# A change to a kernel

A Trainium2 kernel in raw Bass. Each change is traced through the code before it is run; then its result is given, and at the end why.

## The inputs

From the reference program:

~~~python
D_MODEL = 1024
BATCH = 1
SEQ = 1024
DEPTH = 1
CTX_LEN = 256
GRID_W = 64
N_MOD = 6
EPS = 1e-6
GLA_HEADS = 4
GLA_DK = 64
GLA_DV = 128
GLA_LR = 16
GLA_TAU = 16.0
GLA_CHUNK = 64
ML_HEADS = 4
ML_DH = 128
ML_CHUNK = 64
CONV_K = 3
N_GROUPS = 4
EXP_PER_GROUP = 8
N_EXPERTS = N_GROUPS * EXP_PER_GROUP
TOP_K = 2
D_EXPERT = 512
MOE_BLOCK = 128
GLA_QK_W = GLA_HEADS * GLA_DK
GLA_V_W = GLA_HEADS * GLA_DV
ML_W = ML_HEADS * ML_DH
MIX_W = GLA_V_W + ML_W
IN_SPLITS = (GLA_QK_W, GLA_QK_W, GLA_V_W, GLA_V_W, 2 * GLA_LR, 2 * ML_W, ML_W, ML_W, 2 * ML_HEADS, 2 * ML_HEADS)
IN_W = sum(IN_SPLITS)
MIX_WIDTH = 512
N_BRANCH = 4
MLA_HEADS = 8
QK_NOPE = 64
QK_ROPE = 32
V_HEAD = 64
Q_LORA = 384
KV_LORA = 256
ROPE_THETA = 10000.0
Q_BLOCK = 128
POOL_WINDOWS = (2, 4, 8, 16)
POOL_GROUP = MIX_WIDTH // 4
SSD_HEADS = 8
SSD_HEADDIM = 64
SSD_GROUPS = 2
SSD_STATE = 64
SSD_CHUNK = 128
CONV_WIDTH = 4
SSD_XBC = SSD_HEADS * SSD_HEADDIM + 2 * SSD_GROUPS * SSD_STATE
LRU_BLOCKS = 8
def setup_inputs(seed=0):
    out = dict(first_inputs(seed))
    for name, value in second_inputs(seed + 1).items():
        if name != "x":
            out[name + "_2"] = value
    return out
def setup_inputs(seed=0):
    import zlib
    import numpy as np
    out = dict(_drawn_inputs(seed))
    spreads = {}
    factors = {'ml_conv_b': 8.0,
     'ml_i_b': 8.0,
     'ml_norm_g': 3.014,
     'router_group_b': 3.49,
     'router_expert_b': 4.253,
     'q_norm_2': 8.0,
     'kv_norm_2': 8.0,
     'ssd_conv_b_2': 48.168,
     'ssd_d_2': 39.336,
     'lru_conv_b_2': 12.986,
     'lru_b_a_2': 200.0,
     'lru_b_i_2': 64.0,
     'g_ple_2': 200.0,
     'pool_scale_2': 5.961,
     'ssd_dt_bias_2': 64.0,
     'ssd_a_log_2': 8.0,
     'ssd_norm_2': 8.0,
     'lru_w_a_2': 2.925,
     'g_mlp_2': 3.628}
    for name, (base, spread) in spreads.items():
        noise = np.random.default_rng([zlib.crc32(name.encode()), seed]).standard_normal(out[name].shape)
        drawn = base * np.exp(spread * noise) if base else spread * noise
        out[name] = __import__('jax').numpy.asarray(drawn.astype(out[name].dtype))
    for name, factor in factors.items():
        out[name] = (out[name] * factor).astype(out[name].dtype)
    return out
~~~

## The kernel

This version passes the check below. Parts that the changes do not touch are left out, as marked.

~~~python
import math
from contextlib import ExitStack
import numpy as np
import concourse.bass as bass
from concourse import mybir
F32 = mybir.dt.float32
I32 = mybir.dt.int32
F32R = mybir.dt.float32r
U32 = mybir.dt.uint32
ALU = mybir.AluOpType
ACT = mybir.ActivationFunctionType
AX = mybir.AxisListType
P = 128
D = 1024
KD = D // P
SEQ, CTX = 1024, 256
TOT = CTX + SEQ
EPS = 1e-6
CH = 128
NCC, NCX = CTX // CH, SEQ // CH
NCH = NCC + NCX
GRID_W = 64
NEG = -1e30
BANK = 512
NE, NG, EG, DE = 32, 4, 8, 512
SLOT = 128
ALIGN = 256
NBLK = SEQ * 2 // SLOT + NE
class Stage:
    def __init__(self, nc, name, align=ALIGN):
        self.nc, self.name, self.stack, self.used, self.align = nc, name, ExitStack(), [], align
# ... lines 32 to 38 left out
    def sb(self, name, shape, dt=F32):
        return self.stack.enter_context(self.nc.sbuf_tensor(f"{self.name}_{name}", shape, dt, align_bytes=self.align if dt == F32R else 32))
    def ps(self, name, shape=(P, BANK)):
        return self.stack.enter_context(self.nc.psum_tensor(f"{self.name}_{name}", list(shape), F32))
    def sem(self, name):
        self.used.append(self.nc.alloc_semaphore(f"{self.name}_{name}"))
        return self.used[-1]
    def sems(self, name, n):
        return [self.sem(f"{name}{i}") for i in range(n)]
class Steps:
    def __init__(self, eng, sem, n=0):
        self.eng, self.sem, self.n = eng, sem, n
    def then(self, ins):
        ins.then_inc(self.sem, 1)
        self.n = self.n + 1
        self.eng.wait_ge(self.sem, self.n)
# ... lines 55 to 72 left out
        self.raw = [s.sb(f"raw{j}", [P, size]) for j in range(2)]
        self.high = [s.sb(f"high{j}", [P, size], F32R) for j in range(2)]
        self.low = [s.sb(f"low{j}", [P, size], F32R) for j in range(2)]
        self.one, self.filled = s.sb("one", [P, 1]), s.sem("filled")
        self.w_in, self.rounded, self.split, self.used = s.sems("w_in", 2), s.sem("rounded"), s.sems("split", 2), s.sems("used", 2)
# ... lines 78 to 102 left out
class Head:
    NT, SLABS, RING = 2 * KD, 4, 4
# ... lines 105 to 114 left out
        self.gain, self.shift = q.sb("gain", [P, 3, KD]), q.sb("shift", [P, 2, KD])
        self.pm, self.ps, self.slab = banks[0], banks[1:4], banks[4:8]
        self.x_in, self.w_in = s.sems("h_x_in", 3), s.sems("h_w_in", self.RING)
# ... lines 118 to 120 left out
        self.moved, self.turned = s.sem("h_moved"), s.sem("h_turned")
# ... lines 122 to 147 left out
        S = self.nc.scalar
# ... lines 149 to 216 left out
        V, st = self.nc.vector, Steps(dve, self.own)
        gain, shift, mod = self.gain, self.shift, self.mod
        def gather(i):
            a, m = self.ARRIVALS[i]
            for k in range(1, KD):
                dve.wait_ge(self.squared, i * KD + k + 1)
                if k > 1:
                    dve.wait_ge(self.gathered, i * (KD - 1) + k - 1)
                V.tensor_tensor(self.acc[:, a:a + m], self.acc[:, a:a + m], self.sq[k % 2][:, 0:m], ALU.add).then_inc(self.gathered, 1)
# ... lines 226 to 280 left out
class Inputs:
    def __init__(self, nc, s, A, R, hh, hl, banks):
        self.nc, self.A, self.R, self.h, self.banks = nc, A, R, (hh, hl), banks
# ... lines 284 to 286 left out
        self.raw, self.high, self.low = ([s.sb(f"{n}{j}", [P, D], dt) for j in range(2)] for n, dt in (("raw", F32), ("high", F32R), ("low", F32R)))
        self.one, self.ob = s.sb("one", [P, 1]), [s.sb(f"ob{j}", [P, BANK]) for j in range(3)]
        self.filled, self.begun, self.taken, self.rounded, self.turned, self.placed = (
            s.sem("z_" + n) for n in ("filled", "begun", "taken", "rounded", "turned", "placed"))
        self.w_in, self.split, self.used, self.stored = s.sems("w_in", 2), s.sems("split", 2), s.sems("used", 2), s.sems("z_stored", 3)
# ... lines 292 to 299 left out
        self.slot = {i: x % 3 for x, i in enumerate(sorted(self.rows + self.out))}
# ... lines 301 to 364 left out
    def rest(self, i):
        return self.A["ada_w"][Head.SLABS + i // 4][:, i % 4 * D:(i % 4 + 1) * D]
    def modulate(self, dve, count):
        for i in range(self.quarters, min(self.quarters + count, N_REST)):
            s = i // 4
            raw = self.spare_in(dve, "quarter", i)
# ... lines 371 to 398 left out
        S = self.nc.scalar
# ... lines 400 to 437 left out
class Embedding:
    UNITS = 2 * KD
    def __init__(self, nc, s, A, R, Z, hs, mem):
        self.nc, self.A, self.R, self.Z = nc, A, R, Z
        self.high, self.low = ([hs[:, x, k, 0:D] for k in range(4)] for x in range(2))
        self.rounded, self.split, self.made, self.taken = (s.sem("e_" + n) for n in ("rounded", "split", "made", "taken"))
# ... lines 444 to 450 left out
    def round(self, act):
        self.Z.arrived(act, len(self.Z.pieces) - 1)
        for i in range(4):
            raw = self.Z.spare_in(act, "part", i)
            self.nc.scalar.activation(self.high[i], raw[:], ACT.Copy).then_inc(self.rounded, 1)
    def halve(self, dve):
        for i in range(4):
            raw = self.Z.spare_in(dve, "part", i)
            dve.wait_ge(self.rounded, i + 1)
            self.nc.vector.tensor_tensor(self.low[i], raw[:], self.high[i].bitcast(F32), ALU.subtract).then_inc(self.split, 1)
    def multiply(self, pe, count):
        for m in range(self.multiplied, min(self.multiplied + count, self.UNITS)):
# ... lines 463 to 468 left out
            cut = slice(c * BANK, (c + 1) * BANK)
# ... lines 470 to 491 left out
class GridConv:
    TILES, QUERIES, ROWS = 8, 4, SEQ // GRID_W
    def __init__(self, nc, s, q, A, R, w, b):
        self.nc, self.A, self.R, self.w, self.b = nc, A, R, w, b
# ... lines 496 to 517 left out
        V, j, rows = self.nc.vector, n % 2, self.ROWS
        st = Steps(dve, self.own, self.steps)
# ... lines 520 to 535 left out
    def gate(self, act, n):
        act.wait_ge(self.summed, n + 1)
        cut = slice(0 if n >= self.QUERIES else CTX, TOT)
# ... lines 539 to 541 left out
class Linear:
# ... lines 543 to 547 left out
        self.nc, self.A, self.R, self.Z, self.pa, self.pk, self.pst, self.C = nc, A, R, Z, pa, pk, pst, C
# ... lines 549 to 579 left out
    def gates_vector(self, dve, C):
        V, st = self.nc.vector, Steps(dve, self.own)
# ... lines 582 to 586 left out
        for n in range(4):
# ... lines 588 to 605 left out
            first, rest = (slice(0, NCC), slice(NCC, NCH)) if d == 0 else (slice(NCC - 1, None, -1), slice(NCH - 1, NCC - 1, -1))
# ... lines 607 to 621 left out
        S, u = self.nc.scalar, self.u
# ... lines 623 to 627 left out
        S, g, u, f = self.nc.scalar, self.g, self.u, self.f
# ... lines 629 to 682 left out
        V = self.nc.vector
        st = Steps(dve, self.own, self.done + 3 * n)
# ... lines 685 to 726 left out
class Memory:
    W = ML_D + 1
    def __init__(self, nc, s, q, A, R, Z, banks, C, earlier):
        self.nc, self.A, self.R, self.Z, self.C, self.earlier = nc, A, R, Z, C, earlier
        self.X, self.Q, self.EQ, self.EX = banks[0:4:2], banks[1:4:2], banks[4], banks[5]
        self.banks = [banks[0], banks[1], banks[4]]
# ... lines 733 to 746 left out
        (self.zeroed, self.got, self.exped, self.rows, self.turned, self.own, self.read, self.k_in, self.queries_in, self.start, self.o_done, self.den_read, self.stepped, self.updated) = (
            s.sem("m_" + n) for n in ("zeroed", "got", "exped", "rows", "turned", "own", "read", "k_in", "queries_in", "start", "o_done", "den_read", "stepped", "updated"))
# ... lines 749 to 764 left out
        V, st = self.nc.vector, Steps(dve, self.own)
# ... lines 766 to 796 left out
        mend, before, kd = self.mend, self.mbefore, self.kd
# ... lines 798 to 808 left out
        S = self.nc.scalar
# ... lines 810 to 818 left out
        S = self.nc.scalar
# ... lines 820 to 850 left out
    def late(self, n, d):
# ... lines 852 to 913 left out
        S, i = self.nc.scalar, n - NCC
# ... lines 915 to 947 left out
    def vector(self, dve):
        V, H, W = self.nc.vector, ML_H, self.W
        heads = lambda x: x.rearrange("p (h t) -> p h t", h=H)
        three = lambda x: x[:, 0:3 * W].rearrange("p (h t) -> p h t", t=W)
        both = lambda x: x[:, 0:2 * W].rearrange("p (d t) -> p d t", t=W)
# ... lines 953 to 957 left out
        st = Steps(dve, self.own, self.steps)
# ... lines 959 to 963 left out
                V.tensor_tensor(self.arg[d][:], self.inter[d][i % 2][:], self.C["cut"][:, d].unsqueeze(1).broadcast_to([P, H, CH]), ALU.add).then_inc(self.masked[d], 1)
# ... lines 965 to 1022 left out
def first_scans(nc, A, R, mod, C):
    with Stage(nc, "zs", align=P) as s:
# ... lines 1025 to 1036 left out
        turned = [pst[:, 0], pst[:, 1]]
        lin_v = lin.v[:].rearrange("p c (h e) -> p c h e", h=GLA_H)
        with nc.Block() as block:
            @block.sync
            def _(sp):
# ... lines 1042 to 1069 left out
            def _(pool):
# ... lines 1071 to 1075 left out
            def _(pe):
# ... lines 1077 to 1104 left out
            def _(act):
# ... lines 1106 to 1147 left out
            def _(dve):
# ... lines 1149 to 1161 left out
class Bridge:
    H, NO, NW, NB, NT, NU = 8, 4, 3, 2, 3, 2 * KD
    def __init__(self, nc, A, R, C):
        self.nc, self.A, self.R, self.C, self.mod = nc, A, R, C, C["mod"]
    def overlay(self, t):
        self.out = [t.sb(f"out{j}", [P, 2, D]) for j in range(self.NO)]
# ... lines 1168 to 1195 stand in the diff
        self.w, self.rb = s.sb("w", [P, KD, NG + NE]), s.sb("rb", [P, NG + NE])
        self.gn, self.gain, self.rc, self.ss = s.sb("gn", [P, KD]), s.sb("gain", [P, 2, KD]), s.sb("rc", [P, NCX]), s.sb("ss", [P, NCX, self.H])
        self.ids, self.first, self.tokf = s.sb("ids", [P, NE]), s.sb("first", [P, NG]), s.sb("tokf", [P, NCX])
        self.bids, self.slot, self.sloti = s.sb("bids", [P, NBLK + 2]), s.sb("slot", [P, P]), s.sb("sloti", [P, P], I32)
        self.pt = [s.ps(f"pt{j}", [P, 2, BANK]) for j in range(2)]
        self.banks, self.lb, self.sm = [s.ps(f"b{j}") for j in range(self.NB)], s.ps("lb"), s.ps("sm")
        self.o_in, self.gate_in, self.w_in, self.x1_in, self.x1_out, self.row_out = (
            s.sems(n, k) for n, k in (("o_in", NCX), ("gate_in", 2), ("w_in", 2), ("x1_in", self.NT), ("x1_out", self.NT), ("row_out", 2)))
        (self.gn_in, self.g_in, self.added, self.squared, self.reduced, self.meant, self.rooted, self.inverted, self.normed, self.turned, self.silu,
         self.gained, self.gained_too, self.gated, self.rounded, self.left, self.w_high, self.split, self.used, self.x1_done, self.x1_sq, self.x1_gained,
         self.gathered, self.spread, self.shifted, self.biased, self.bias_read, self.logits, self.lt_done, self.summed, self.x_meant, self.x_rooted, self.x_inverted,
         self.l_turned, self.l_done, self.r_turned, self.r_moved, self.r_shifted, self.own, self.chosen, self.parted, self.soft, self.counted, self.noted, self.marked, self.listed,
         self.idx_out) = (s.sem(n) for n in (
# ... lines 1209 to 1217 left out
        A, R = self.A, self.R
# ... lines 1219 to 1281 left out
    def gpsimd(self, pool):
# ... lines 1283 to 1314 left out
        for b in range(2):
            pool.wait_ge(self.idx_out, b + 1)
            G.indirect_dma_start(out=self.rows_in[b][:], out_offset=None, in_=self.R["h2rows"],
                                 in_offset=bass.IndirectOffsetOnAxis(ap=self.idx[:, b:b + 1], axis=0)).then_inc(self.x_in[b], 16)
    def tensor(self, pe):
        T, C, mod = self.nc.tensor, self.C, self.mod
# ... lines 1321 to 1328 left out
        def unit(u):
# ... lines 1330 to 1336 left out
            cut, j = self.half(u // KD), u % self.NW
# ... lines 1338 to 1376 left out
        def count():
            pe.wait_ge(self.x1_done, self.NU - 1)
# ... lines 1379 to 1381 left out
            T.matmul(pos[:, 0:n], C["earlier"][:], flat(self.both), start=True, stop=False)
            T.matmul(pos[:, 0:n], C["ones"][:], flat(self.cum), start=False, stop=True).then_inc(self.counted, 1)
            pe.wait_ge(self.lt_done, 2)
            T.matmul(self.lb[:, 0:NE], C["ones"][:], self.cum[:, NCX - 1, :], start=True, stop=False)
            T.matmul(self.lb[:, 0:NE], C["ones"][:], self.both[:, NCX - 1, :], start=False, stop=True).then_inc(self.counted, 1)
        def listing(b):
            pe.wait_ge(self.marked, b + 1)
# ... lines 1389 to 1395 stand in the diff
        pe.wait_ge(self.g_in, 80)
        for k in range(KD):
            mm = T.matmul(self.banks[1][:, 0:E], mod[:, 3 * KD + k, 0:1].broadcast_to([P, P]), self.w[:, k, :], start=k == 0, stop=k == KD - 1)
        mm.then_inc(self.biased, 1)
# ... lines 1400 to 1423 left out
        rows(4)
        rows(5)
        rows(6)
        rows(7)
# ... lines 1428 to 1433 stand in the diff
            act.wait_ge(self.added, c + 1)
            S.activation(self.out[c % self.NO][:, 1], self.out[c % self.NO][:, 0], ACT.Square).then_inc(self.squared, 1)
        def gates(c, x):
            act.wait_ge(self.gate_in[x], 16 * (c + 1))
            S.activation(self.gate[:, 4 * x:4 * x + 4], self.gate[:, 4 * x:4 * x + 4], (ACT.Silu, ACT.Sigmoid)[x]).then_inc(self.silu, 1)
        def gains(c):
            act.wait_ge(self.gn_in, 16)
            act.wait_ge(self.silu, 2 * c + 2)
# ... lines 1442 to 1446 left out
        def round_(c):
            act.wait_ge(self.gated, c + 1)
            S.activation(self.mixh[:, :, c * CH:(c + 1) * CH], self.t[c % 2][:], ACT.Copy).then_inc(self.rounded, 1)
        def high(u):
            act.wait_ge(self.w_in[u % 2], 16 * (u // 2 + 1))
            if u >= self.NW:
                act.wait_ge(self.used, u - self.NW + 1)
            S.activation(self.wh[u % self.NW][:], self.wraw[u % 2][:], ACT.Copy).then_inc(self.w_high, 1)
# ... lines 1455 to 1539 left out
        for x in range(2):
            S.activation(self.shift[:, x * BANK:(x + 1) * BANK], self.pt[0][:, x], ACT.Copy).then_inc(self.shifted, 1)
# ... lines 1542 to 1556 left out
        taken(14)
        rows(3)
        taken(15)
        logits(1)
# ... lines 1561 to 1566 stand in the diff
        st = Steps(dve, self.own)
        heads = lambda x: x.rearrange("p (h e) -> p h e", h=H)
        def prologue():
            dve.wait_ge(self.g_in, 80)
            st.then(V.tensor_scalar(self.gain[:, 1, :], mod[:, 4 * KD:5 * KD, 0], 1.0, None, ALU.add))
            st.then(V.tensor_tensor(self.gain[:, 0, :], self.gain[:, 0, :], self.gain[:, 1, :], ALU.mult))
            st.then(V.tensor_scalar(self.first[:], self.ids[:, 0:NG], -1.0, float(NG), ALU.mult, ALU.add))
            dve.wait_ge(self.noted, 2)
            st.then(V.tensor_copy(self.tokf[:], self.tok[:, :, 0]))
            st.then(V.tensor_copy(self.slot[:], self.sloti[:]))
        def bias():
            dve.wait_ge(self.biased, 1)
            V.tensor_tensor(self.rb[:], self.banks[1][:, 0:NG + NE], self.rb[:], ALU.add).then_inc(self.bias_read, 1)
# ... lines 1580 to 1588 left out
        def norm(c):
# ... lines 1590 to 1592 left out
            V.tensor_tensor(heads(self.out[c % self.NO][:, 1]), heads(self.out[c % self.NO][:, 0]), self.ss[:, c].unsqueeze(2).broadcast_to([P, H, CH]), ALU.mult).then_inc(self.normed, 1)
        def gate(c):
# ... lines 1595 to 1597 left out
            if c >= 2:
                dve.wait_ge(self.left, c - 1)
            V.tensor_tensor(self.t[c % 2][:], self.pt[c % 2][:].rearrange("p b (n t) -> p (b n) t", t=CH), self.gate[:, :, c % 4 * CH:(c % 4 + 1) * CH], ALU.mult).then_inc(self.gated, 1)
        def low(c):
            at = slice(c * CH, (c + 1) * CH)
            dve.wait_ge(self.rounded, c + 1)
# ... lines 1604 to 1609 left out
        def gather(u):
            dve.wait_ge(self.x1_sq, u + 1)
            n = self.sums_up_to(u)
            if n > 1:
                dve.wait_ge(self.gathered, n - 1)
            V.tensor_tensor(self.acc[:], self.acc[:], self.sqx[:], ALU.add).then_inc(self.gathered, 1)
# ... lines 1616 to 1628 left out
        def choose(c):
            s = slice(4 * c, 4 * c + 4)
            gl, el = self.L[:, s, 0:NG], self.L[:, s, NG:NG + NE]
            oh, key, em, gm = self.oh[:, s], self.key[:, s], self.em[:, s], self.gm[:, s]
# ... lines 1633 to 1640 left out
            V.tensor_tensor(groups(em), groups(el), every(oh), ALU.mult).then_inc(self.own, 1)
# ... lines 1642 to 1655 left out
        def cumulate(c):
# ... lines 1657 to 1663 left out
            V.tensor_tensor(self.cum[:, last], self.cum[:, last - 1], self.both[:, last - 1], ALU.add).then_inc(self.chosen, 1)
        def soften(c):
            s = slice(4 * c, 4 * c + 4)
            V.tensor_tensor(self.e5[:, s, NG], self.top[:, s, 1], self.top[:, s, 0], ALU.subtract).then_inc(self.parted, 1)
            V.tensor_tensor(self.e5[:, s, 0:NG], self.L[:, s, 0:NG], self.gm[:, s].unsqueeze(2).broadcast_to([P, 4, NG]), ALU.subtract).then_inc(self.parted, 1)
        def weigh(c):
            s, wt = slice(4 * c, 4 * c + 4), self.C["wt"]
            dve.wait_ge(self.soft, c + 1)
            st.then(V.tensor_reduce(self.gs[:, s], self.e5[:, s, 0:NG], AX.X, ALU.add))
            st.then(V.tensor_scalar(self.t8[:, s], self.e5[:, s, NG], 1.0, None, ALU.add))
            st.then(V.tensor_tensor(self.gs[:, s], self.gs[:, s], self.t8[:, s], ALU.mult))
            st.then(V.reciprocal(wt[:, s, 0], self.gs[:, s]))
            st.then(V.tensor_tensor(wt[:, s, 1], wt[:, s, 0], self.e5[:, s, NG], ALU.mult))
        def mark():
# ... lines 1678 to 1691 stand in the diff
            nb, ends = self.nb, self.ends
            dve.wait_ge(self.counted, 2)
            V.memset(self.one[:], 1.0).then_inc(self.own, 1)
            st.n += 1
            st.then(V.tensor_scalar(nb[:], self.lb[:, 0:NE], 1.0 / SLOT, 0.5 - 0.5 / SLOT, ALU.mult, ALU.add))
# ... lines 1697 to 1700 left out
            st.then(V.scalar_tensor_tensor(self.base[:], self.before[:].unsqueeze(1).broadcast_to([P, NCX, NE]), float(SLOT), pos, ALU.mult, ALU.add))
# ... lines 1702 to 1706 left out
        def blocks():
            ends, bids, evens = self.ends, self.bids, self.evens
            st.then(V.scalar_tensor_tensor(evens[:], bids[:], 2.0, ends[:, NE - 1:NE].broadcast_to([P, NBLK + 2]), ALU.mult, ALU.is_lt))
            st.then(V.tensor_reduce(self.before[:, 0:1], evens[:], AX.X, ALU.add))
            st.then(V.tensor_copy(self.pairs[:], self.before[:, 0:1]))
            st.then(V.tensor_tensor(self.le[:], bids[:].unsqueeze(2).broadcast_to([P, NBLK + 2, NE]),
                                    ends[:].unsqueeze(1).broadcast_to([P, NBLK + 2, NE]), ALU.is_ge))
            st.then(V.tensor_reduce(bids[:], self.le[:], AX.X, ALU.add))
            st.then(V.tensor_scalar(bids[:], bids[:], float(NE - 1), None, ALU.min))
            st.then(V.tensor_copy(self.owner[:], bids[:]))
# ... lines 1717 to 1768 left out
        dve.wait_ge(self.left, NCX)
# ... lines 1770 to 1789 left out
        gather(13)
        x1(15)
        gather(14)
        gather(15)
        mean(1)
        logits(1)
        choose(1)
        cumulate(1)
        mark()
# ... lines 1799 to 1816 stand in the diff
        x = B.rows_in
# ... lines 1818 to 1825 stand in the diff
            def count(eng):
                return eng.value_load(pairs[0:1, 0:1], min_val=NE // 2, max_val=NBLK // 2)
            @block.sync
            def _(sp):
                def unit(m, slot, e, part):
                    if not isinstance(m, int) or m >= 3:
                        sp.wait_ge(left, m * 2 - 4)
                    sp.dma_start(raw[slot][:], A["expert_w"][e * 3 + part]).then_inc(raw_in[slot], 16)
# ... lines 1834 to 1837 left out
                with sp.Fori(0, n) as i:
                    for j in range(2):
                        b = i * 2 + j
                        after = sp.value_load(owner[0:1, bass.ds(b + 1, 1)], min_val=0, max_val=NE - 1)
                        later = sp.value_load(owner[0:1, bass.ds(b + 2, 1)], min_val=0, max_val=NE - 1)
                        unit(b * 3 + 4, 1, after, 1)
                        unit(b * 3 + 5, 2, later, 0)
                        unit(b * 3 + 6, 0, after, 2)
# ... lines 1846 to 1854 stand in the diff
                for c in range(NCX):
# ... lines 1856 to 1865 stand in the diff
                        pool.wait_ge(x_in[j], i * 16 + 16)
                        gather(b + 2, j)
                for j in range(2):
                    pool.wait_ge(x_in[j], n * 16 + 16)
            @block.tensor
            def _(pe):
                def rows_turned(b, i, j):
                    pe.wait_ge(x_in[j], i * 16 + 16)
# ... lines 1874 to 1876 left out
                def up(u, out, start, j, halves=(0, 1)):
                    for x_ in halves:
                        pe.wait_ge(left, start + x_ + 1)
                        for k in range(4 * x_, 4 * x_ + 4):
                            cut = slice(k * DE, (k + 1) * DE)
                            mm = product3(nc, out[:], (xh[j][:, k, :], xl[j][:, k, :]), (wh[u][:, cut], wl[u][:, cut]), k == 0, k == KD - 1)
                        mm.then_inc(used, 1)
                def hid_turned(b):
                    pe.wait_ge(hid_done, b + 1)
                    for k in range(DE // P):
                        mm = nc.tensor.transpose(pt[:, k * P:(k + 1) * P], hid[:, k * P:(k + 1) * P], C["ident"][:])
                    mm.then_inc(h_turned, 1)
                rows_turned(0, 0, 0)
                pe.wait_ge(xl_done, 1)
                up("g", pg, 0, 0)
                n = count(pe)
                with pe.Fori(0, n) as i:
                    for j in range(2):
                        b = i * 2 + j
                        pe.wait_ge(xl_done, b + 1)
                        rows_turned(b + 1, i + j, 1 - j)
                        up("u", pu, b * 6 + 2, j)
                        pe.wait_ge(xl_done, b + 2)
                        pe.wait_ge(silu, b + 1)
# ... lines 1901 to 1903 left out
                        pe.wait_ge(hl_done, b + 1)
                        pe.wait_ge(taken, b)
                        for x_ in range(2):
                            pe.wait_ge(left, b * 6 + (7 + x_))
                            for k in range(2 * x_, 2 * x_ + 2):
                                for g in range(2):
                                    cut = slice(k * D + g * BANK, k * D + (g + 1) * BANK)
                                    mm = product3(nc, py[:, g * BANK:(g + 1) * BANK], (hh[:, k, :], hl[:, k, :]),
                                                  (wh["o"][:, cut], wl["o"][:, cut]), k == 0, k == DE // P - 1)
                            mm.then_inc(used, 1)
            @block.scalar
            def _(act):
                S = nc.scalar
                def high(u, slot, loads, x_):
                    act.wait_ge(raw_in[slot], loads * 16 + 16)
                    S.activation(half(wh[u], x_), half(raw[slot], x_), ACT.Copy).then_inc(rounded, 1)
                def rows_high(b, j):
                    act.wait_ge(turned, b + 1)
                    S.activation(xh[j][:], turn(px[:]), ACT.Copy).then_inc(xh_done, 1)
# ... lines 1923 to 1933 stand in the diff
                    for x_ in range(2):
                        high(u, m % 3, m // 3, x_)
                act.wait_ge(C["cleared"], 32)
                n = count(act)
                with act.Fori(0, n) as i:
                    for j in range(2):
                        b = i * 2 + j
                        rows_high(b + 1, 1 - j)
                        for x_ in range(2):
                            act.wait_ge(used, b * 6 + (3 + x_))
                            high("u", 1, b + 1, x_)
                        act.wait_ge(h_turned, b + 1)
                        S.activation(hh[:], turn(pt[:]), ACT.Copy).then_inc(hh_done, 1)
                        for x_ in range(2):
                            act.wait_ge(used, b * 6 + (5 + x_))
# ... lines 1949 to 1958 left out
                        act.dma_start(R["yrows"][bass.ds(b * SLOT, SLOT), :], y[j][:]).then_inc(stored[j], 16)
# ... lines 1960 to 1963 left out
            def _(dve):
                V = nc.vector
                def low(u, slot, order, x_):
                    dve.wait_ge(rounded, order + 1)
                    V.tensor_tensor(half(wl[u], x_), half(raw[slot], x_), half(wh[u], x_).bitcast(F32), ALU.subtract).then_inc(left, 1)
                def rows_rest(b, j):
                    dve.wait_ge(xh_done, b + 1)
# ... lines 1971 to 1992 left out
def first_block(nc, A, R, C):
    with Stage(nc, "b1") as s:
# ... lines 1995 to 1997 left out
        with Stage(nc, "moe") as m:
            B = Bridge(nc, A, R, C)
# ... lines 2000 to 2003 left out
            with Stage(nc, "br") as s:
                B.room(s)
                with nc.Block() as block:
                    @block.sync
                    def _(sp):
                        B.load(sp)
                    @block.gpsimd
                    def _(pool):
                        B.gpsimd(pool)
                    @block.tensor
                    def _(pe):
                        B.tensor(pe)
                    @block.scalar
                    def _(act):
                        B.scalar(act)
                    @block.vector
                    def _(dve):
# ... lines 2021 to 2035 left out
class Join:
    NR = 4
    def __init__(self, nc, s, q, A, R, C, high, rest, gains, banks):
        self.nc, self.A, self.R, self.C, self.h, self.gains = nc, A, R, C, (high, rest), gains
# ... lines 2040 to 2048 left out
        self.got, self.x_in = s.sems("j_got", self.NR), s.sems("j_x_in", 4)
# ... lines 2050 to 2061 left out
    def residual(self, sp, q):
        cut = slice(q * 2 * P, (q + 1) * 2 * P)
# ... lines 2064 to 2076 left out
    def gather(self, pool, t):
        if t >= self.NR:
            pool.wait_ge(self.mixed, t - self.NR + 1)
        for k in range(2):
            self.nc.gpsimd.indirect_dma_start(out=self.r[t % self.NR][k][:], out_offset=None, in_=self.R["yrows"],
                                              in_offset=bass.IndirectOffsetOnAxis(ap=self.dest[:, t, k:k + 1], axis=0)).then_inc(self.got[t % self.NR], 16)
    def cut(self, c):
# ... lines 2084 to 2099 left out
        V, st = self.nc.vector, Steps(dve, self.own)
# ... lines 2101 to 2171 left out
        S = self.nc.scalar
# ... lines 2173 to 2208 left out
    def tensor(self, pe, unit):
        T, C = self.nc.tensor, self.C
# ... lines 2211 to 2262 left out
class Projection:
    def __init__(self, nc, s, A, R, h, banks):
        self.nc, self.R, self.h, self.total, self.banks = nc, R, h, 2 * N_UG, banks
        self.W = Weights(nc, s, A["w_ug"], D, N_UG)
        self.ob = [s.sb(f"ob{j}", [P, SEQ]) for j in range(2)]
        self.begun, self.taken, self.stored = s.sem("begun"), s.sem("u_taken"), s.sems("u_stored", 2)
# ... lines 2269 to 2286 left out
    def unit(self, pe, *ms, part=None):
# ... lines 2288 to 2292 left out
        for k in range(KD) if part is None else range(part * KD // 2, (part + 1) * KD // 2):
            for m in ms:
                n, c = divmod(m, 2)
                cut = slice(c * BANK, (c + 1) * BANK)
# ... lines 2297 to 2330 left out
class Rope:
# ... lines 2332 to 2335 left out
    def room(self, q):
# ... lines 2337 to 2342 left out
        V, st, cosf, sinf = self.nc.vector, Steps(dve, self.own), self.cos, self.sin
# ... lines 2344 to 2367 left out
        self.nc, self.A, self.R, self.F, self.ps = nc, A, R, F, banks
        self.room, self.g = ([q.sb(f"{n}{j}", [P, w]) for j in range(4)] for n, w in (("x", PAD + SEQ), ("g", SEQ)))
# ... lines 2370 to 2376 left out
        self.x_in, self.g_in = s.sem("l_x_in"), s.sem("l_g_in")
# ... lines 2378 to 2391 left out
        V, st = self.nc.vector, Steps(dve, self.own)
# ... lines 2393 to 2435 left out
        S, a, t, sp8 = self.nc.scalar, self.a, self.t, self.sp8
# ... lines 2437 to 2469 left out
        self.nc, self.A, self.R, self.F, self.ps, self.buf = nc, A, R, F, banks, buf
# ... lines 2471 to 2486 left out
        V, st, pad = self.nc.vector, Steps(dve, self.own), PAD
# ... lines 2488 to 2525 left out
        self.nc, self.A, self.R, self.F, self.ps, self.C, self.earlier = nc, A, R, F, banks, C, earlier
# ... lines 2527 to 2536 left out
            self.xb, self.S, self.t = [f.sb(f"xb{j}", [P, SH * SHD]) for j in range(2)], f.sb("S", [P, SH * SHD]), f.sb("t", [P, SH * SHD])
# ... lines 2538 to 2564 left out
        V, C = self.nc.vector, self.C
        st = Steps(dve, self.own)
# ... lines 2567 to 2593 left out
            V.tensor_tensor(self.L[i % 2][:], self.L[i % 2][:], C["cut"][:, 0:1, :].broadcast_to([P, SH, P]), ALU.min).then_inc(self.lready, 1)
# ... lines 2595 to 2702 left out
        S, ps = self.nc.scalar, self.ps
# ... lines 2704 to 2755 left out
class Attention:
# ... lines 2757 to 2759 left out
        self.nc, self.A, self.R, self.F, self.ps, self.C, self.rope, self.earlier = nc, A, R, F, banks, C, rope, earlier
# ... lines 2761 to 2938 left out
    def vector(self, dve):
# ... lines 2940 to 2961 left out
        def query(h):
            for c in range(2):
                cut = slice(c * BANK, (c + 1) * BANK)
# ... lines 2965 to 2989 left out
        for n in range(MH * self.QB):
# ... lines 2991 to 2996 left out
            sm = self.sm[n % 2]
# ... lines 2998 to 3011 left out
def mixers(nc, A, R, C, h, gains):
    with Stage(nc, "m") as s:
# ... lines 3014 to 3026 left out
        with nc.Block() as block:
            @block.sync
            def _(sp):
# ... lines 3030 to 3052 left out
            def _(pool_):
# ... lines 3054 to 3058 left out
            def _(pe):
# ... lines 3060 to 3066 left out
            def _(act):
# ... lines 3068 to 3075 left out
            def _(dve):
# ... lines 3077 to 3080 left out
                ssd.vector(dve)
                att.vector(dve)
                dve.wait_ge(F.taken, 2 * N_UG)
# ... lines 3084 to 3094 stand in the diff
        total = 4 * KD
        with nc.Block() as block:
            def y_of(b):
                return R["y"][4 * b:4 * b + 4].rearrange("k p t -> p k t")
            @block.sync
            def _(sp):
                sp.dma_start(yr[:], y_of(BRANCHES[0])).then_inc(y_in, 16)
                for n in range(total):
                    if n % 2 == 0:
# ... lines 3104 to 3106 left out
                        sp.dma_start(W.raw[i % 2][:], W.w[i]).then_inc(W.w_in[i % 2], 16)
# ... lines 3108 to 3114 left out
            def _(pool):
                W.halve(pool)
            @block.tensor
            def _(pe):
                for n in range(total):
# ... lines 3120 to 3123 left out
                    for c in range(2):
                        cut = slice(c * BANK, (c + 1) * BANK)
# ... lines 3126 to 3134 left out
            def _(act):
# ... lines 3136 to 3152 left out
            def _(dve):
# ... lines 3154 to 3185 left out
def second_block(nc, A, R, C, out):
    tiles_of = lambda r: r.rearrange("k p t -> p k t")
    with Stage(nc, "b2") as s:
        gains = s.sb("gains", [P, 4, KD])
        high, rest = s.sb("high", [P, KD, SEQ], F32R), s.sb("rest", [P, KD, SEQ], F32R)
# ... lines 3191 to 3193 left out
class Tail:
    NB, PAIRS, FIRST = 7, 16, 16
# ... lines 3196 to 3523 left out
        def high(f):
            if f < self.NF:
                g, x = self.order[f]
                if f >= self.FIRST and x in self.s_buf:
                    act.wait_ge(self.summed, self.sum_at[g, x])
                else:
                    act.wait_ge(self.ff1_in[g % 2], 32 * (g // 2 + 1))
            else:
                v = f - self.NF
                if self.PASSES[v // 16][1]:
                    act.wait_ge(self.wsummed, self.wsum_at[v])
                else:
                    act.wait_ge(self.ff2_in[v % 4], self.loads[v])
            S.activation(self.wh[:, f % 4], self.source(f), ACT.Copy).then_inc(self.rounded, 1)
# ... lines 3538 to 3649 left out
    def vector(self, dve):
        V = self.nc.vector
        def gather(j, n):
            dve.wait_ge(self.squared, KD * j + n + 1)
            if n >= 2:
                dve.wait_ge(self.gathered, (KD - 1) * j + n - 1)
            V.tensor_tensor(self.acc[j][:], self.acc[j][:], self.sq[j][n % 2][:], ALU.add).then_inc(self.gathered, 1)
# ... lines 3657 to 3908 left out
def tail(nc, A, R, C, out, high, rest, gains):
    with Stage(nc, "t") as s:
        T = Tail(nc, s, A, R, C, out, high, rest, gains)
        with nc.Block() as block:
            @block.sync
            def _(sp):
                T.load(sp)
            @block.gpsimd
            def _(pool):
                T.low(pool)
            @block.tensor
            def _(pe):
                T.tensor(pe)
            @block.scalar
            def _(act):
                T.scalar(act)
            @block.vector
            def _(dve):
# ... lines 3927 to 3931 left out
def program(nc, A, out):
    R = {k: nc.dram_tensor(k, shape, F32, kind="Internal").ap() for k, shape in SCRATCH.items()}
    R["slots"] = nc.dram_tensor("slots", ((NBLK + 2) * SLOT, 16), I32, kind="Internal").ap()
    with Stage(nc, "all") as s:
# ... lines 3936 to 3941 left out
        with nc.Block() as block:
            @block.vector
            def _(dve):
# ... lines 3945 to 4060 left out
~~~

## The check

Each version is built for the chip and then run in the instruction-level simulator with its race detector on. The run must end, and the outputs must be finite and agree with the reference within bounds. A version can fail by a data race, a semaphore race, a deadlock, NaN or inf, wrong values, a read of memory that it has not written, or a refusal by the build. The simulator fills memory that was never written with NaN and refuses most reads of bytes that still belong to an earlier tile.

## Change 1, to the kernel above

~~~diff
--- before.py
+++ after.py
@@ -1168,28 +1168,32 @@
         self.gate = t.sb("gate", [P, KD, BANK])
         self.t = [t.sb(f"t{j}", [P, KD, CH]) for j in range(2)]
     def small(self, m):
-        self.idx, self.tok = m.sb("idx", [P, 2], I32), m.sb("tok", [P, NCX, 16], I32)
+        self.idx, self.tok = m.sb("idx", [P, 3], I32), m.sb("tok", [P, NCX, 16], I32)
         self.owner, self.pairs = m.sb("owner", [P, NBLK + 2], I32), m.sb("pairs", [P, 1], I32)
     def keep(self, m):
         self.raw = [m.sb(f"raw{j}", [P, 4 * D]) for j in range(2)]
         self.rows_in = [m.sb(f"rows_in{j}", [P, D]) for j in range(2)]
-        self.raw_in, self.x_in = m.sems("raw_in", 3), m.sems("x_in", 2)
+        self.late_rows = m.sb("late_rows", [P, 4 * D])
+        self.mixh, self.mixl = m.sb("mixh", [P, KD, SEQ], F32R), m.sb("mixl", [P, KD, SEQ], F32R)
+        self.raw_in, self.x_in, self.e_rounded = m.sems("raw_in", 3), m.sems("x_in", 2), m.sem("e_rounded")
+    def expert_halves(self):
+        high, low = (t[:].rearrange("p k t -> p (k t)") for t in (self.mixh, self.mixl))
+        return ({u: t[:, x * 4 * D:(x + 1) * 4 * D] for x, u in enumerate("gu")} for t in (high, low))
     def room(self, s):
-        self.row = [s.sb(f"row{j}", [P, D]) for j in range(2)]
-        self.L, self.em, self.top = s.sb("L", [P, NCX, NG + NE]), s.sb("em", [P, NCX, NE]), s.sb("top", [P, NCX, 8])
+        room, by_expert = self.late_rows, lambda x: x.rearrange("p (c e) -> p c e", e=NE)
+        self.row, self.shift, self.lt = [room[:, 0:D], room[:, D:2 * D]], room[:, 2 * D:3 * D], room[0:NG + NE, 3 * D:3 * D + BANK]
+        self.em, self.both = by_expert(room[:, 3 * D + BANK:3 * D + BANK + NCX * NE]), by_expert(room[:, 4 * D - NCX * NE:4 * D])
+        self.L, self.top = s.sb("L", [P, NCX, NG + NE]), s.sb("top", [P, NCX, 8])
         self.topi, self.topf = s.sb("topi", [P, NCX, 8], U32), s.sb("topf", [P, NCX, 2])
-        self.hot, self.both, self.cum = s.sb("hot", [P, NCX, 2, NE]), s.sb("both", [P, NCX, NE]), s.sb("cum", [P, NCX, NE])
-        self.shift = s.sb("shift", [P, D])
+        self.hot, self.cum = s.sb("hot", [P, NCX, 2, NE]), s.sb("cum", [P, NCX, NE])
         self.oh, self.key, self.e5 = s.sb("oh", [P, NCX, NG]), s.sb("key", [P, NCX, NG]), s.sb("e5", [P, NCX, NG + 1])
-        self.mixh, self.mixl = s.sb("mixh", [P, KD, SEQ], F32R), s.sb("mixl", [P, KD, SEQ], F32R)
         self.x1g = s.sb("x1g", [P, KD, SEQ])
         with Stage(self.nc, s.name + "l") as t:
-            self.le, self.evens, self.marks = t.sb("le", [P, NBLK + 2, NE]), t.sb("evens", [P, NBLK + 2]), t.sb("marks", [P, NCX, P])
+            self.le, self.evens, self.marks = t.sb("le", [P, NBLK + 2, NE]), t.sb("evens", [P, NBLK + 2]), [t.sb(f"marks{j}", [P, NCX, P]) for j in range(2)]
             self.nb, self.ends, self.before, self.one = (t.sb(n, [P, NE]) for n in ("nb", "ends", "before", "one"))
             self.base, self.destf, self.late, self.one_in = t.sb("base", [P, NCX, NE]), t.sb("destf", [P, NCX, 2]), t.sb("late", [P, NCX, 2]), t.sb("one_in", [P, NCX])
         self.wraw = [s.sb(f"wraw{j}", [P, D]) for j in range(2)]
         self.wh, self.wl = ([s.sb(f"{n}{j}", [P, D], F32R) for j in range(self.NW)] for n in ("wh", "wl"))
-        self.lt = s.sb("lt", [NG + NE, BANK])
         self.gm, self.gs, self.t8 = (s.sb(n, [P, NCX]) for n in ("gm", "gs", "t8"))
         self.x1 = [s.sb(f"x1{j}", [P, BANK]) for j in range(self.NT)]
         self.sqx, self.acc = s.sb("sqx", [P, BANK]), s.sb("acc", [P, BANK])
@@ -1389,7 +1393,7 @@
             pe.wait_ge(self.x1_done, self.NU)
             pe.wait_ge(self.l_done, NCX)
             for c in range(NCX):
-                mm = T.matmul((self.banks[1], self.sm)[b][:, 0:1], self.marks[:, c, :], self.tokf[:, c:c + 1], start=c == 0, stop=c == NCX - 1)
+                mm = T.matmul((self.banks[1], self.sm, self.lb)[b][:, 0:1], self.marks[b // 2][:, c, :], self.tokf[:, c:c + 1], start=c == 0, stop=c == NCX - 1)
             mm.then_inc(self.listed, 1)
         for c in range(4):
             turn(c)
@@ -1428,6 +1432,7 @@
         count()
         listing(0)
         listing(1)
+        listing(2)
     def scalar(self, act):
         S = self.nc.scalar
         def square(c):
@@ -1561,6 +1566,13 @@
         root_x(1)
         for ch in range(4, NCX):
             rows(ch)
+        act.wait_ge(self.used, self.NU)
+        high, _ = self.expert_halves()
+        for j, u in enumerate("gu"):
+            act.wait_ge(self.raw_in[j], 16)
+            for x in range(2):
+                cut = slice(x * 2 * D, (x + 1) * 2 * D)
+                S.activation(high[u][:, cut], self.raw[j][:, cut], ACT.Copy).then_inc(self.e_rounded, 1)
         soft(1)
     def vector(self, dve):
         V, mod, H = self.nc.vector, self.mod, self.H
@@ -1678,14 +1690,14 @@
             dve.wait_ge(self.counted, 1)
             pos = self.banks[0][:, 0:NCX * NE].rearrange("p (c e) -> p c e", e=NE)
             st.then(V.scalar_tensor_tensor(self.one_in[:], pos[:, :, 0], 1.0, self.both[:, :, 0], ALU.add, ALU.mult))
-            spot()
-        def mark_next():
-            st.then(V.tensor_scalar(self.late[:], self.destf[:], 1.0 - SLOT, 0.0, ALU.add, ALU.max))
-            st.then(V.scalar_tensor_tensor(self.late[:], self.destf[:], 2.0 * SLOT, self.late[:], ALU.is_lt, ALU.mult))
+            spot(0)
+        def mark_next(b):
+            st.then(V.tensor_scalar(self.late[:], self.destf[:], 1.0 - b * SLOT, 0.0, ALU.add, ALU.max))
+            st.then(V.scalar_tensor_tensor(self.late[:], self.destf[:], (b + 1.0) * SLOT, self.late[:], ALU.is_lt, ALU.mult))
             st.then(V.tensor_reduce(self.one_in[:], self.late[:], AX.X, ALU.add))
-            spot()
-        def spot():
-            V.tensor_tensor(self.marks[:], self.slot[:].unsqueeze(1).broadcast_to([P, NCX, P]), self.one_in[:].unsqueeze(2).broadcast_to([P, NCX, P]), ALU.is_equal).then_inc(self.marked, 1)
+            spot(b)
+        def spot(b):
+            V.tensor_tensor(self.marks[b // 2][:], self.slot[:].unsqueeze(1).broadcast_to([P, NCX, P]), self.one_in[:].unsqueeze(2).broadcast_to([P, NCX, P]), ALU.is_equal).then_inc(self.marked, 1)
         def place():
             n = NCX * NE
             pos = self.banks[0][:, 0:n].rearrange("p (c e) -> p c e", e=NE)
@@ -1799,18 +1811,22 @@
         place()
         dve.wait_ge(self.listed, 1)
         V.tensor_copy(self.idx[:, 0:1], self.banks[1][:, 0:1]).then_inc(self.idx_out, 1)
-        mark_next()
+        mark_next(1)
         soften(1)
+        mark_next(2)
+        blocks()
         dve.wait_ge(self.listed, 2)
         V.tensor_copy(self.idx[:, 1:2], self.sm[:, 0:1]).then_inc(self.idx_out, 1)
-        blocks()
         weigh(1)
+        dve.wait_ge(self.listed, 3)
+        V.tensor_copy(self.idx[:, 2:3], self.lb[:, 0:1]).then_inc(self.idx_out, 1)
 def experts(nc, A, R, C, B):
     U = 4 * D
     with Stage(nc, "ex") as s:
         owner, pairs, raw_in, x_in = B.owner, B.pairs, B.raw_in, B.x_in
-        raw = [*B.raw, s.sb("raw2", [P, U])]
-        wh, wl = ({u: s.sb(f"{n}{u}", [P, U], F32R) for u in "guo"} for n in ("wh", "wl"))
+        raw = [*B.raw, B.late_rows]
+        wh, wl = B.expert_halves()
+        wh["o"], wl["o"] = s.sb("who", [P, U], F32R), s.sb("wlo", [P, U], F32R)
         xh, xl = ([s.sb(f"{n}{j}", [P, KD, P], F32R) for j in range(2)] for n in ("xh", "xl"))
         hid, hh, hl = s.sb("hid", [P, DE]), s.sb("hh", [P, DE // P, P], F32R), s.sb("hl", [P, DE // P, P], F32R)
         idx, y = ([s.sb(f"{n}{j}", shape, dt) for j in range(2)] for n, shape, dt in (("idx", [P, 16], I32), ("y", [P, D], F32)))
@@ -1818,8 +1834,9 @@
         px, py, pg, pu, pt = s.ps("px", [P, 2 * BANK]), s.ps("py", [P, 2 * BANK]), s.ps("pg"), s.ps("pu"), s.ps("pt")
         carry = s.sb("carry", [P, 1])
         idx_in, scattered, stored = s.sem("idx_in"), s.sem("scattered"), s.sems("stored", 2)
-        (carried, rounded, left, used, turned, xh_done, xl_done, silu, hid_done, h_turned, hh_done, hl_done, taken) = (s.sem(n) for n in (
-            "carried", "rounded", "left", "used", "turned", "xh_done", "xl_done", "silu", "hid_done", "h_turned", "hh_done", "hl_done", "taken"))
+        rounded = B.e_rounded
+        (carried, left, used, turned, xh_done, xl_done, silu, hid_done, h_turned, hh_done, hl_done, taken) = (s.sem(n) for n in (
+            "carried", "left", "used", "turned", "xh_done", "xl_done", "silu", "hid_done", "h_turned", "hh_done", "hl_done", "taken"))
         turn = lambda t: t.rearrange("p (k t) -> p k t", t=P)
         half = lambda t, x: t[:, x * 2 * D:(x + 1) * 2 * D]
         with nc.Block() as block:
@@ -1846,9 +1863,9 @@
             @block.gpsimd
             def _(pool):
                 def gather(b, j):
-                    pool.wait_ge(carried, b - 1)
+                    pool.wait_ge(carried, b - 2)
                     pool.dma_start(idx[j][:], R["slots"][bass.ds(b * SLOT, SLOT), :]).then_inc(idx_in, 16)
-                    pool.wait_ge(idx_in, (b - 1) * 16)
+                    pool.wait_ge(idx_in, (b - 2) * 16)
                     nc.gpsimd.tensor_tensor(carry[:], C["ones"][:, 0:1], C["ones"][:, 0:1], ALU.add).then_inc(carried, 1)
                     nc.gpsimd.indirect_dma_start(out=x[j][:], out_offset=None, in_=R["h2rows"],
                                                  in_offset=bass.IndirectOffsetOnAxis(ap=idx[j][:, 0:1], axis=0)).then_inc(x_in[j], 16)
@@ -1856,10 +1873,18 @@
                     for k in range(2):
                         nc.gpsimd.indirect_dma_start(out=R["slots"], out_offset=bass.IndirectOffsetOnAxis(ap=C["dest"][:, c, k:k + 1], axis=0),
                                                      in_=B.tok[:, c, :], in_offset=None).then_inc(scattered, 16)
+                    if c == 0:
+                        pool.wait_ge(turned, 1)
+                        pool.wait_ge(x_in[0], 16)
+                        nc.gpsimd.indirect_dma_start(out=x[0][:], out_offset=None, in_=R["h2rows"],
+                                                     in_offset=bass.IndirectOffsetOnAxis(ap=B.idx[:, 2:3], axis=0)).then_inc(x_in[0], 16)
                 pool.wait_ge(scattered, 16 * 2 * NCX)
                 nc.gpsimd.tensor_tensor(carry[:], C["ones"][:, 0:1], C["ones"][:, 0:1], ALU.add).then_inc(carried, 1)
+                pool.wait_ge(turned, 2)
+                pool.wait_ge(x_in[1], 16)
+                gather(3, 1)
                 n = count(pool)
-                with pool.Fori(0, n) as i:
+                with pool.Fori(1, n) as i:
                     for j in range(2):
                         b = i * 2 + j
                         pool.wait_ge(turned, b + 1)
@@ -1923,11 +1948,7 @@
                 def gate(b):
                     act.wait_ge(hid_done, b)
                     S.activation(hid[:], pg[:], ACT.Silu).then_inc(silu, 1)
-                for x_ in range(2):
-                    high("g", 0, 0, x_)
                 rows_high(0, 0)
-                for x_ in range(2):
-                    high("u", 1, 0, x_)
                 act.wait_ge(used, 2)
                 S.activation(hid[:], pg[:], ACT.Silu).then_inc(silu, 1)
                 for m, u in ((2, "g"), (3, "o")):
@@ -3084,11 +3105,11 @@
 def merge(nc, A, R, high, rest):
     with Stage(nc, "me") as s:
         turns = 4 * KD // 2
+        yh, yl = [high[:, 4:8], s.sb("yh", [P, 4, SEQ], F32R)], [rest[:, 4:8], s.sb("yl", [P, 4, SEQ], F32R)]
         W = Weights(nc, s, A["w_branch"], D, turns)
         acc, t = s.sb("acc", [P, KD, SEQ]), s.sb("t", [P, SEQ])
         g = [s.sb(f"g{j}", [P, SEQ]) for j in range(4)]
         yr = s.sb("yr", [P, 4, SEQ])
-        yh, yl = [high[:, 4:8], s.sb("yh", [P, 4, SEQ], F32R)], [rest[:, 4:8], s.sb("yl", [P, 4, SEQ], F32R)]
         ps = [s.ps(f"p{j}", [P, 2 * BANK]) for j in range(4)]
         y_in, y_high, y_low, g_in, gated, summed, weighed, added, rounded, left = (
             s.sem("y_in"), s.sem("y_high"), s.sem("y_low"), s.sems("g_in", 4), *(s.sem(n) for n in ("gated", "summed", "weighed", "added", "acc_rounded", "left")))
~~~

### Trace

**Step 1. Inventory.**
- `small`: `idx` goes from [P,2] to [P,3].
- `keep`: adds `late_rows` (16 KiB), moves `mixh`/`mixl` in, and adds semaphore `e_rounded`. `expert_halves` gives flat views.
- `room`: `row`, `shift`, `lt`, `em`, `both` become views of `late_rows`. `marks` becomes two buffers.
- PE: `listing` takes a third bank (`lb`) and `listing(2)` is added.
- ACT: rounds "g" and "u" into `mixh` at the end of the bridge.
- DVE: `mark_next(b)`, `spot(b)`, `blocks()` moved earlier, third index copy.
- `experts`: `raw[2]`, `wh`, `wl`, `rounded` come from B. Pool gathers block 2 from `B.idx` and block 3 by hand, and its loop starts at 1. ACT loses four `high` calls.
- `merge`: `yh`/`yl` are allocated before W.

**Step 2. Views of `late_rows` (4096 floats).** `row` takes 0–2047, `shift` 2048–3071, `lt` 3072–3583 on partitions 0–35, `em` 3584–3839 and `both` 3840–4095. They are disjoint and end at exactly 4096. Each is an AP, and the printed uses (`self.both[:, :, 0]`, `self.em[:, s]`) index it like a handle. All start at partition 0.

**Step 3. Space.** The moved tensors were 8192+4096+2048+1024+1024 = 16384 bytes, equal to `late_rows`. In `experts`, `raw2` and the g/u halves (16+64 KiB) are replaced by B's buffers of the same size. Neither stage grows, apart from alignment padding.

**Step 4. Do `mixh` or `late_rows` meet the `overlay` buffers wrongly?** If both groups start at one base (lines 2000–2003 are left out), `out` is 32 KiB, `gate` 16, `t` 8: 57344 bytes. `keep` places raw 32, rows_in 8, late_rows 16: also 57344. So `mixh` starts just where `t` ends, and ACT's `round_` may write `mixh` while `t` is live.
The views do fall on `gate` and `t`. `row` is where it was. `shift` formerly began at 49152+6848 = 56000, inside `t[1]` (53248–57344), so it already needed chunk 7's last read of `t` to be over. Now it lies on `t[0]`, which is finished earlier. `lt` is new on `t[1]`. Its writers are left out, but logits need `x1g`, and the DVE has `dve.wait_ge(self.left, NCX)` before its late x1 work. Which x1 calls precede that wait is not printed. This stays a small doubt.

**Step 5. `marks` doubled in the small overlay.** le 6400, evens 200 (224 padded), marks 8192, then four of 128, base 1024 and small ones: about 16.5 KB. They share bytes with `wraw` (8192) and the start of `wh`, below the 32 KiB of that group. The last readers are units 13–15. `mark()` follows `x1(15)` on DVE, and `counted` needs PE's `x1_done` ≥ 15, with x1(15) reading unit 15's product. No live weight is hit.

**Step 6. Third listing.** Block b accepts destinations d with d+1−128b > 0 and d < 128(b+1). For b=1 that gives the old constants −127 and 256; for b=2, −255 and 384. The kept value is 1..128, as for block 0's pos+1. A token's two choices belong to different experts, hence different blocks, so the sum over the two has at most one nonzero term.
Buffers: `spot(0)` and `spot(1)` use marks[0], the second after `listed` ≥ 1. `spot(2)` uses marks[1], so `listing(1)` may still read marks[0]. `one_in` is rewritten after `spot(1)` with two waited DVE steps between, on a strict FIFO queue: the read is over.
`lb` last held the expert counts. `place()` reads it in a waited step before `marked` reaches 3, and `listing(2)` is behind `marked` ≥ 3. Its copy waits `listed` ≥ 3. PE writes banks[1], sm and lb while DVE reads a different bank: no PSUM collision.

**Step 7. `blocks()` earlier.** It writes evens, before, pairs, le, bids, owner. Neither `listing` nor the index copies read these, and `base` was already made from `before` in `place`. Closed.

**Step 8. ACT tail rounding.** `act.wait_ge(self.used, self.NU)` is 16, PE's unit completions in order, so every matmul reading `mixh` is over; DVE's `low` reads preceded them. Then `raw_in[j]` ≥ 16. Is `raw[1]` loaded in the bridge? The load lines are left out, but `keep` holds two raw buffers with their semaphores, and the printed `unit` numbering makes m=0 and 1 fill them. If the load came only in `experts`, this would hang; nothing printed shows that. `soft(1)` comes after, and only `weigh(1)` among printed DVE calls needs it. That now delays `listed` ≥ 3's copy but not PE, so no cycle forms.

**Step 9. `rounded` carried over.** Order before was g0, g1, u0, u1 = 1..4, and the four bridge increments give the same. ACT then continues with m=2 "g", after `used` ≥ 2. DVE's `low` waits order+1 and writes `mixl` views, with `mixl`'s readers finished in the bridge. `e_rounded` belongs to stage m, which outlives `br`. Views keep F32R, and slices are bitcast as before.

**Step 10. Pool by hand.** x_in[0] is 16 from the bridge. At c=0, `turned` ≥ 1 shows PE has read x[0], then the block 2 gather brings 32. `rows_turned(2, 1, 0)` waits 32: right. After all scatters `carried`=1. `turned` ≥ 2 frees x[1]; `gather(3,1)` waits carried 1, loads idx[1], idx_in 16, carried 2, and x_in[1] becomes 32, matching `rows_turned(3, 1, 1)`.
i=1, j=0, b=2: turned ≥ 3, x_in[0] ≥ 32, `gather(4,0)`: carried ≥ 2, idx_in ≥ 32. j=1: `gather(5,1)`: carried ≥ 3, idx_in ≥ 48, with idx[1]'s old reader finished by x_in[1] ≥ 32. Middle i=8: x_in ≥ 144, and 2+7 = 9 gathers have been made: 144. End: 2+(n−1) = n+1 increments of 16, the final wait n·16+16. n is at least 16.
Does `turned` ≥ 2 depend on Pool? PE's block 1 transpose needs x_in[1] ≥ 16 from the bridge and xl_done 1, neither behind Pool's later work. No cycle.

**Step 11. Cross-block bytes.** `B.idx[:, 2:3]` is DVE's last bridge write, and nobody waits `idx_out` ≥ 3. Only the end of the Block and Stage orders it, and their code is left out. The semaphore itself is cleaned there, which needs the same completion. `raw[2]` as `late_rows` is loaded by DMA in `experts`; `row`'s stores must be over because the bridge's gathers may read any row of `h2rows`, though those waits are left out.

**Step 12. Merge.** Only the allocation order changes, with the same sizes and no new sharing inside the stage.

**Step 13. Weighing.** No printed line gives a failure. The riskiest new access is Pool's gather of block 2 into x[0], closed by `pool.wait_ge(turned, 1)`. Residual doubts are `lt` over `t[1]`, the raw loads, and the unwaited third index. The forecast is a pass.

Verdict before the run: it passes the check (chance of passing: 77 in 100).

### Result

The version passed the check.

## Why change 1 passed

A near version failed with a data race:

~~~text
RaceCondition: Single-core race (core 0)
READ(mn_gate) without proper synchronization with prior op WRITE(moe_mixh) which is Activation instruction #568, but this READ is only synchronized with Activation instructions through #566.
Prior Instruction I-6742 : ACT Activation wait:S[br_gated]>=1 out=[dt.float32r@moe_mixh_set:[[8192, 128], [1024, 8], [1, 128]]] in=[dt.float32@mn_t0_set:[[1024, 128], [1, 1024]], 0, 1, 0] func=ActivationFunctionType.Copy  update:S[br_rounded]++1
[cut]
~~~

From that version to this one (the hunks that bear on the fault; 2 others are left out):

~~~diff
--- before.py
+++ after.py
@@ -1174,4 +1174,5 @@
         self.raw = [m.sb(f"raw{j}", [P, 4 * D]) for j in range(2)]
         self.rows_in = [m.sb(f"rows_in{j}", [P, D]) for j in range(2)]
+        self.late_rows = m.sb("late_rows", [P, 4 * D])
         self.mixh, self.mixl = m.sb("mixh", [P, KD, SEQ], F32R), m.sb("mixl", [P, KD, SEQ], F32R)
         self.raw_in, self.x_in, self.e_rounded = m.sems("raw_in", 3), m.sems("x_in", 2), m.sem("e_rounded")
@@ -1180,9 +1181,10 @@
         return ({u: t[:, x * 4 * D:(x + 1) * 4 * D] for x, u in enumerate("gu")} for t in (high, low))
     def room(self, s):
-        self.row = [s.sb(f"row{j}", [P, D]) for j in range(2)]
-        self.L, self.em, self.top = s.sb("L", [P, NCX, NG + NE]), s.sb("em", [P, NCX, NE]), s.sb("top", [P, NCX, 8])
+        room, by_expert = self.late_rows, lambda x: x.rearrange("p (c e) -> p c e", e=NE)
+        self.row, self.shift, self.lt = [room[:, 0:D], room[:, D:2 * D]], room[:, 2 * D:3 * D], room[0:NG + NE, 3 * D:3 * D + BANK]
+        self.em, self.both = by_expert(room[:, 3 * D + BANK:3 * D + BANK + NCX * NE]), by_expert(room[:, 4 * D - NCX * NE:4 * D])
+        self.L, self.top = s.sb("L", [P, NCX, NG + NE]), s.sb("top", [P, NCX, 8])
         self.topi, self.topf = s.sb("topi", [P, NCX, 8], U32), s.sb("topf", [P, NCX, 2])
-        self.hot, self.both, self.cum = s.sb("hot", [P, NCX, 2, NE]), s.sb("both", [P, NCX, NE]), s.sb("cum", [P, NCX, NE])
-        self.shift = s.sb("shift", [P, D])
+        self.hot, self.cum = s.sb("hot", [P, NCX, 2, NE]), s.sb("cum", [P, NCX, NE])
         self.oh, self.key, self.e5 = s.sb("oh", [P, NCX, NG]), s.sb("key", [P, NCX, NG]), s.sb("e5", [P, NCX, NG + 1])
         self.x1g = s.sb("x1g", [P, KD, SEQ])
~~~

The weak place is where `mixh` starts, now that it lives beside the early overlay. The overlay holds `out` (32768 bytes), `gate` (16384) and `t` (8192), 57344 in all. `raw`, `rows_in` and `late_rows` take 32768 + 8192 + 16384, also 57344. If both groups share one base, as the near run's message suggests though the lines are left out, `mixh` begins just past `t`.

The near version lacks `self.late_rows = m.sb("late_rows", [P, 4 * D])`. There `mixh` starts just past 40960, inside `gate` (32768 to 49152). The message names that pair: a READ of `mn_gate` not ordered with the Activation copy from `mn_t0` into `moe_mixh`, waiting `br_gated`>=1, which is `round_` for chunk 0. Its rows k=0 and k=1 fall on `gate` rows 4 and 6. The reader's engine and chunk are not printed.

The deciding rule, from the message, is that a read must be synchronized with an earlier write of the same bytes; the byte layout comes from the code. The new buffer fills the gap, and `room` spends it on `row`, `shift`, `lt`, `em` and `both`, which together use its 4096 floats. Those views still lie over `gate` and `t`, and the pass covers them in the simulator only.

On a chip. No chip run of this version is shown, and a pass in the simulator leaves that open.

The trace in hindsight. The forecast was right. Step 4 decided it: it placed `late_rows` between `rows_in` and `mixh` and got 57344 on both sides, the spacing whose absence fails in the near version. The sums 16384, 6848, 56000, 16512 and the Pool counts 32, 144 and n+1 hold.

Step 4 rested on the left-out base and x1 order, Step 8 on the left-out load of `raw[1]`, Step 9 on the left-out rounding orders, and Step 11 on the left-out stage ending and `h2rows` waits. The run settles, for the simulator, `lt` over `t[1]`, the raw loads and the third index with no printed wait on it.

To carry over. When a buffer moves from a late stage to a longer-lived one whose space an earlier overlay shares, add up the bytes before it and compare its start with the overlay's end. Whatever still lies over the overlay must be ordered after the overlay's last readers of those bytes.
